# A change to a kernel

A Trainium2 kernel in raw Bass. Each change is traced through the code before it is run; then its result is given, and at the end why.

## The inputs

From the reference program:

~~~python
D_MODEL = 1024
BATCH = 1
SEQ = 512
DEPTH = 1
N_META = 16
GRID_W = 64
NA_WIN_ROWS = 8
NA_WIN_COLS = 16
NA_HEADS = 8
NA_HEAD_DIM = 64
NA_WIDTH = NA_HEADS * NA_HEAD_DIM
GLA_HEADS = 4
GLA_DK = 64
GLA_DV = 128
GLA_KW = GLA_HEADS * GLA_DK
GLA_VW = GLA_HEADS * GLA_DV
GLA_GATE_RANK = 16
GLA_GATE_TAU = 16.0
GLA_CHUNK = 64
MIX_WIDTH = NA_WIDTH + GLA_VW
IN_COLS = 3 * NA_WIDTH + 2 * GLA_KW + 2 * GLA_VW + 2 * GLA_GATE_RANK
D_FF = 2816
CONV_W = 3
RMS_EPS = 1e-6
N_HEADS = 8
HEAD_DIM = 64
ATTN_WIDTH = N_HEADS * HEAD_DIM
IDX_HEADS = 8
IDX_DIM = 64
TOPK_MAX = 256
Q_BLOCK = 128
CONV_CH = 512
CONV_WIDTH = 31
D_FF_2 = -(-8 * D_MODEL // (3 * 256)) * 256
N_MOD = 6
EPS = 1e-6
_drawn_inputs = setup_inputs
def setup_inputs(seed=0):
    out = dict(first_inputs(seed))
    for name, value in second_inputs(seed + 1).items():
        if name != "x":
            out[name + "_2"] = value
    return out
def setup_inputs(seed=0):
    import zlib
    import numpy as np
    out = dict(_drawn_inputs(seed))
    spreads = {}
    factors = {'ffn_conv_b': 3.201,
     'norm_mix_g_2': 8.0,
     'b_dw_2': 23.913,
     'conv_ln_g_2': 37.753,
     'conv_ln_b_2': 39.032,
     'norm_ffn_g_2': 8.0,
     'b_ada_2': 4.335,
     'norm_final_g_2': 7.697}
    for name, (base, spread) in spreads.items():
        noise = np.random.default_rng([zlib.crc32(name.encode()), seed]).standard_normal(out[name].shape)
        drawn = base * np.exp(spread * noise) if base else spread * noise
        out[name] = __import__('jax').numpy.asarray(drawn.astype(out[name].dtype))
    for name, factor in factors.items():
        out[name] = (out[name] * factor).astype(out[name].dtype)
    return out
~~~

## The kernel

This version passes the check below. Parts that the changes do not touch are left out, as marked.

~~~python
import numpy as np
import concourse.bass as bass
from concourse import mybir
from contextlib import ExitStack
F32 = mybir.dt.float32
F32R = mybir.dt.float32r
I32 = mybir.dt.int32
ALU = mybir.AluOpType
ACT = mybir.ActivationFunctionType
AX = mybir.AxisListType
P = 128
D = 1024
KD = D // P
SEQ = 512
META = 16
T = META + SEQ
EPS = 1e-6
GRID_W, GRID_R = 64, 8
NA_H, DH = 8, 64
GLA_H, DK, DV, CHUNK = 4, 64, 128, 64
# ... lines 21 to 27 left out
FT0 = 12
FT = T - FT0
TOPK = 128
TAKEN = -3e38
RING = 3
# ... lines 33 to 38 left out
VCOL = {}
_at = 0
for _n, _w in VECS:
    VCOL[_n] = _at
    _at += _w
NVEC = _at
# ... lines 45 to 48 left out
U0 = {}
_at = 0
for _n, _w in UNITS:
    U0[_n] = _at
    _at += _w
NUNIT = _at
T0 = {}
_at = 0
for _n, _w in UNITS:
    T0[_n] = _at
# ... lines 59 to 66 left out
def build(nc, wstream, ada, hT, vecs, consts, masks, scanm, bias, up, out):
    ctx = ExitStack()
    with ctx:
        def sb(name, shape, at, dt=F32):
            return nc.alloc_sbuf_tensor_at(name, shape, dt, offset=at)
# ... lines 72 to 79 left out
        uhi = sb("uhi", [P, KD, T], at, F32R); at += KD * T * 4
        ulo = sb("ulo", [P, KD, T], at, F32R); at += KD * T * 4
        raw = sb("raw", [P, RING, BLK * P], at); at += RING * BLK * P * 4
        whi = sb("whi", [P, RING, BLK * P], at, F32R); at += RING * BLK * P * 4
        wlo = sb("wlo", [P, RING, BLK * P], at, F32R); at += RING * BLK * P * 4
        vec = sb("vec", [P, NVEC], at); at += -(-4 * NVEC // 64) * 64
        ident = sb("ident", [P, P], at); at += 512
        ones = sb("ones", [P, P], at); at += 512
        one_col = sb("one_col", [P, 1], at); at += 64
        small = sb("small", [P, 160], at); at += 640
        A0 = -(-at // 64) * 64
        def arena(offset):
            return A0 + offset
        def v(name, k=0, n=1):
            return vec[:, VCOL[name] + k:VCOL[name] + k + n]
        csilu = small[:, 0:8]
        mod = small[:, 8:56]
        gm2 = small[:, 56:64]
        gf2 = small[:, 64:72]
        mx = small[:, 72:80]
# ... lines 100 to 107 stand in the diff
        qna = sb("qna", [P, 4, T], arena(o)); o += 8448
        kna = sb("kna", [P, 4, T], arena(o)); o += 8448
        vna = sb("vna", [P, 5, 512], arena(o)); o += 10240
        vglT = sb("vglT", [P, 4, T], arena(o - 10240))
        vgl = sb("vgl", [P, 5, 512], arena(o)); o += 10240
        sg = sb("sg", [P, 4, T], arena(o)); o += 8448
        biasn = sb("biasn", [P, NA_H, 48 * 8], arena(o)); o += 12288
        KEND = o
        kend = sb("kend", [P, 4, T], arena(o)); o += 8448
        QDEC = o
# ... lines 118 to 120 left out
        QGL = o
# ... lines 122 to 137 left out
        S = sb("S", [P, 2, NCHUNK, 2, DV], U_AT + 10240)
        Amat = sb("Amat", [P, 2, 512], U_AT + 28672)
        oT = sb("oT", [P, 4, T], arena(KEND))
        onaT = sb("onaT", [P, 4, T], arena(QDEC))
        gsq = sb("gsq", [P, GLA_H, T], U_AT)
        grs = sb("grs", [P, GLA_H, T], arena(KINV))
# ... lines 144 to 151 stand in the diff
        av = sb("av", [P, 3, FT + 4], arena(FB))
        ag = sb("ag", [P, 3, FT + 4], arena(FB + 6240))
        tv = sb("tv", [P, 3, SEQ], arena(FB + 12480))
        tg = sb("tg", [P, 3, SEQ], arena(FB + 18624))
        yf = sb("yf", [P, 3, SEQ], arena(FB + 24768))
        m1 = sb("m1", [P, KD, FT], arena(0))
# ... lines 158 to 199 left out
        G = ctx.enter_context(nc.psum_tensor("G", [P, 2, 2, 512], F32))
        B4 = ctx.enter_context(nc.psum_tensor("B4", [P, 4, 512], F32))
        def norm_halves(W):
            return (1, W) if W <= 512 else (2, W // 2)
        ROWS4 = [(0, META + SEQ // 2), (META + SEQ // 2, SEQ // 2)]
        NORMS = {"mix_pre": (0, T), "mix_post": (1, FT), "ffn_pre": (2, FT), "ffn_post": (3, SEQ),
# ... lines 206 to 211 stand in the diff
            return {"mix_pre": (sq1, ub1, rstd1), "ffn_post": (sq3, ub3, rstd3),
                    "mix2": (sq4, ub4, rstd4)}.get(norm, (sq2, ub2, rstd2))
        block = ctx.enter_context(nc.Block())
        @block.sync
        def _(sp):
            for k in range(KD):
                sp.dma_start(h[:, k, :], hT[:, k, :]).then_inc(s[f"h_in{k % 2}"], 16)
            sp.dma_start(vec[:, :], vecs).then_inc(s["vec_in"], 16)
# ... lines 220 to 225 left out
            for n in range(RING):
                load_unit(n, n, None)
            sp.dma_start(ident[:, :], consts[:, 0:P]).then_inc(s["ident_in"], 16)
# ... lines 229 to 231 left out
            sp.dma_start(biasn[:, :, :], bias).then_inc(s["bias_in"], 16)
# ... lines 233 to 244 left out
        def _(pool):
            pool.memset(one_col[:, :], 1.0).then_inc(s["one_col"], 1)
            pool.wait_ge(s["one_col"], 1)
            def split_unit(n, i, arrived):
                pool.wait_ge(s[f"unit_in{i}"], arrived)
                pool.tensor_tensor(whi[:, i, :], raw[:, i, :], one_col[:, 0:1].broadcast_to([P, BLK * P]),
                                   ALU.mult).then_inc(s["unit_hi"], 1)
# ... lines 252 to 256 left out
            with pool.Fori(1, NUNIT // RING) as i:
                for r in range(RING):
                    pool.wait_ge(s["unit_used"], RING * i + r - (RING - 1))
                    split_unit(RING * i + r, r, 16 * i + 16)
            for n in range(NUNIT // RING * RING, NUNIT):
                pool.wait_ge(s["unit_used"], n - (RING - 1))
                split_unit(n, n % RING, 16 * (n // RING) + 16)
        @block.tensor
        def _(pe):
            def sums(norm):
                r, W = NORMS[norm]
                nh, hw = norm_halves(W)
                if norm in ADDED:
                    pe.wait_ge(s["sq_added"], (KD - 1) * (ADDED.index(norm) + 1))
# ... lines 271 to 281 left out
            def split_ready(group, k):
                pe.wait_ge(s["ulo_done"], KD * SPLITS[group] + k + 1)
# ... lines 284 to 287 left out
            def product(dst, slot, blocks, hi, lo, off, W, first=True, last=True, ready=None, halves=None):
                nh, hw = norm_halves(W)
                halves = halves or [(x * hw, hw) for x in range(nh)]
                for i, (b, k) in enumerate(blocks):
                    if ready:
                        ready(k)
                    for j, (w, u) in enumerate(((whi, hi), (whi, lo), (wlo, hi))):
                        for x, (x0, xw) in enumerate(halves):
                            ins = pe.matmul(dst[:, x, 0:xw], w[:, slot, b * P:(b + 1) * P],
                                            u[:, k, off + x0:off + x0 + xw],
# ... lines 298 to 309 stand in the diff
            for name in ("z", "q_gl", "k_gl"):
                for i in range(dict(UNITS)[name]):
                    fm_tile(U0[name] + i, T0[name] + i, group="mix_pre" if name == "z" else None)
            pe.wait_ge(s["up_in"], 16)
            pe.wait_ge(s["evac_done"], T0["z"] + 1)
# ... lines 315 to 323 left out
            def by_token(sig, src, i, bank):
# ... lines 325 to 356 left out
            for i in range(NCHUNK - 1):
                for d, c in ((0, i), (1, NCHUNK - 1 - i)):
                    tile, p0, n, _t = chunk_place(c)
                    bank = 2 * (i % 2) + d
# ... lines 361 to 364 left out
                    for hh in range(GLA_H):
                        hp, par = hh // 2, hh % 2
# ... lines 367 to 370 left out
            def gla_scores(i):
# ... lines 372 to 374 left out
                for par in range(2):
                    bank = 2 * (i % 2) + par
# ... lines 377 to 413 left out
            for hh in range(GLA_H):
                pe.wait_ge(s["gsq_done"], hh + 1)
                for x in range(2):
                    bank = B4[:, 2 * (hh % 2) + x, 0:T // 2] if hh < 2 else G[:, hh % 2, x, 0:T // 2]
# ... lines 418 to 420 left out
            def na_scores(st):
                a, hp = st // 4, st % 4
                c0, W = na_window(a)
                if st >= 2:
                    pe.wait_ge(s["na_s"], st - 1)
                else:
                    pe.wait_ge(s["gln_done"], st + 1)
                for par in range(2):
                    bank = 2 * (st % 2) + par
# ... lines 430 to 436 left out
            def na_transposes(st):
# ... lines 438 to 442 left out
                for par in range(2):
                    pe.wait_ge(s["na_p"], 2 * st + par + 1)
                    for b in range(nb):
                        pe.transpose(G[:, 0, par, b * P:(b + 1) * P], sc[:, st % 3, par, b * P:(b + 1) * P], ident[:, :])
                    pe.transpose(G[0:META, 0, par, 384:512], sc[:, st % 3, par, 8 * W:8 * W + META], ident[:, :])\
                        .then_inc(s["na_t_ps"], 1)
            def na_values(st):
                a, hp = st // 4, st % 4
                c0, W = na_window(a)
                nb = W // 16
                for par in range(2):
                    hh = 2 * hp + par
                    pe.wait_ge(s["na_pt1" if par else "na_pt0"], st + 1)
                    if st % 4 == 0 and par == 0 and a >= 2:
                        pe.wait_ge(s["na_evac"], a - 1)
                    for b in range(nb):
                        pe.matmul(G[:, 1, a % 2, hh * DH:(hh + 1) * DH], pt[:, st % 2, par, b * P:(b + 1) * P],
                                  vna[:, c0 // 16 + b, hh * DH:(hh + 1) * DH], start=(b == 0), stop=False)
                    pe.matmul(G[:, 1, a % 2, hh * DH:(hh + 1) * DH], pt[0:META, st % 2, par, 384:512],
                              vna[0:META, 4, hh * DH:(hh + 1) * DH], start=False, stop=True)\
                        .then_inc(s["na_o_ps"], 1)
# ... lines 464 to 470 stand in the diff
                    na_scores(st)
                if st == 1:
                    pe.wait_ge(s["gln_done"], 4)
                if 1 <= st <= 16:
                    na_transposes(st - 1)
                if 2 <= st <= 17:
# ... lines 477 to 503 stand in the diff
                for half in range(2):
                    n = U0[name] + 2 * p + half
                    t = T0[name] + 2 * p + half
                    pe.wait_ge(s["unit_split"], n + 1)
                    pe.wait_ge(s["evac_done"], t - 1)
                    product(G[:, (T0[name] + half) % 2], (U0[name] + 2 * x + half) % RING, [(k, k) for k in range(KD)],
                            uhi, ulo, 0, W,
                            ready=(lambda k: split_ready(group, k)) if group and half == 0 else None)\
                        .then_inc(s["unit_used"], 1)
            def ffn_in(name, group, W):
                for p in range(4):
                    ffn_pair(name, p, p, group if p == 0 else None, W)
# ... lines 516 to 518 left out
            def ffn_out(name):
                pe.wait_ge(s["ylow_done"], JF * (1 if name == "ffn_out" else 2))
                with pe.Fori(0, KD // 2) as i:
                    for r in range(2):
                        for x in range(3):
                            pe.wait_ge(s["unit_split"], 6 * i + (U0[name] + 3 * r + x + 1))
# ... lines 525 to 643 left out
            for i in range(8):
# ... lines 645 to 649 left out
                product(G[:, t % 2], n % RING, [(k, k) for k in range(KD)], mh, ml, 0, SEQ,
                        ready=(lambda k: pe.wait_ge(s["ml_done"], k + 1)) if i == 0 else None)\
# ... lines 652 to 657 left out
        def _(act):
# ... lines 659 to 673 left out
            def root(norm):
                r, W = NORMS[norm]
                nh, hw = norm_halves(W)
                rstd = scratch(norm)[2]
# ... lines 678 to 681 left out
                act.activation(rstd[:, 0:W].rearrange("p (x w) -> p x w", x=nh), B4[:, 0:nh, 0:hw], ACT.Ln,
                               bias=v("eps"), scale=1.0 / D).then_inc(s["ln_done"], 1)
                act.wait_ge(s["ln_done"], r + 1)
                act.activation(rstd[:, 0:W], rstd[:, 0:W], ACT.Exp, scale=-0.5).then_inc(s["rstd_done"], 1)
            def high(group, norm, off, shift=None):
                W = NORMS[norm][1]
                for k in range(KD):
# ... lines 689 to 691 left out
                    else:
                        ins = act.activation(uhi[:, k, off:off + W], scratch(norm)[1][:, k % 2, 0:W], ACT.Identity,
                                             bias=shift(k))
# ... lines 695 to 715 left out
            def gate(j):
# ... lines 717 to 727 left out
                act.activation(dec[:, j, 1:NCHUNK], kend[:, j, ends[1]:ends[1] + CHUNK * (NCHUNK - 2) + 1:CHUNK], ACT.Exp,
                               scale=1.0 / 16)
# ... lines 730 to 745 left out
            def vgl_evac(i):
                n = P if i < 4 else META
                act.wait_ge(s["vgl_ps"], i + 1)
                act.activation(vgl[0:n, i, :], B4[0:n, i % 4, :], ACT.Copy).then_inc(s["vgl_done"], 1)
# ... lines 750 to 761 left out
            for i in range(5):
                n = P if i < 4 else META
                act.wait_ge(s["by_token_ps"], i + 1)
                act.activation(vna[0:n, i, :], B4[0:n, i % 4, :], ACT.Copy).then_inc(s["by_token_done"], 1)
            ln_and_exp()
            for i in range(5):
                n = P if i < 4 else META
                act.wait_ge(s["by_token_ps"], i + 6)
                if i == 0:
                    act.wait_ge(s["unit_used"], U0["g_gl"] + 4)
                act.activation(kendT[0:n, i, :], B4[0:n, (i + 5) % 4, :], ACT.Copy).then_inc(s["by_token_done"], 1)
# ... lines 773 to 780 left out
            for hh in range(GLA_H):
                act.activation(gsq[:, hh, :], oT[:, hh, :], ACT.Square).then_inc(s["gsq_done"], 1)
            for hh in range(GLA_H):
                act.wait_ge(s["gss_ps"], hh + 1)
                src = B4[:, 2 * (hh % 2):2 * (hh % 2) + 2, 0:T // 2] if hh < 2 else G[:, hh % 2, :, 0:T // 2]
                act.activation(grs[:, hh, :].rearrange("p (x w) -> p x w", x=2), src, ACT.Ln,
                               bias=v("eps"), scale=1.0 / DV).then_inc(s["gln_done"], 1)
            act.wait_ge(s["gln_done"], 4)
            act.activation(grs[:, :, :], grs[:, :, :], ACT.Exp, scale=-0.5).then_inc(s["grs_done"], 1)
            def na_exp(st):
# ... lines 791 to 793 left out
                if st % 4 == 0 and a >= 2:
                    act.wait_ge(s["na_rinv"], a - 1)
                for par in range(2):
                    hh = 2 * (st % 4) + par
                    act.activation(sc[:, st % 3, par, 0:8 * W + META], sc[:, st % 3, par, 0:8 * W + META], ACT.Exp,
                                   bias=nmx[:, 2 * (st % 3) + par:2 * (st % 3) + par + 1],
                                   accum_out=row_sum[:, a % 2, hh:hh + 1]).then_inc(s["na_p"], 1)
            def na_turned(a, n=P):
                act.wait_ge(s["na_turned"], a + 1)
                for f in range(4):
                    if a < 4:
                        dst = onaT[:, f, META:T].rearrange("p (r c) -> p c r", r=GRID_R)[:, 16 * a:16 * a + 16, :]
                        src = G[:, 1, a % 2, f * P:(f + 1) * P].rearrange("p (c r) -> p c r", r=GRID_R)
                    else:
                        dst, src = onaT[:, f, 0:META], G[:, 1, 0, f * P:f * P + n]
                    ins = act.activation(dst, src, ACT.Copy, scale=v("na_gain", f))
# ... lines 810 to 821 stand in the diff
                if st >= 2:
                    act.wait_ge(s["na_o_ps"], 2 * st - 3)
                act.activation(pt[:, st % 2, 0, 0:nb * P], G[:, 0, 0, 0:nb * P], ACT.Copy)
                act.activation(pt[0:META, st % 2, 0, 384:512], G[0:META, 0, 0, 384:512], ACT.Copy).then_inc(s["na_pt0"], 1)
            for st in range(21):
                if 1 <= st <= 16:
                    na_pt_evac(st - 1)
                if st < 16:
# ... lines 830 to 852 stand in the diff
                evac("w_o", i, m1[:, i, :], W=FT)
                act.wait_ge(s["evac_done"], t + 1)
                square("mix_post", i, m1[:, i, :])
            root("mix_post")
            squares("ffn_pre", lambda k: h[:, k, FT0:T], lambda k: act.wait_ge(s["h_done"], k + 1))
            root("ffn_pre")
            high("ffn_pre", "ffn_pre", 0)
            def ffn_evac(name, p, x, half, dst, func=ACT.Copy, W=FT):
                act.wait_ge(s["unit_used"], U0[name] + 2 * p + (half + 1))
                nh, hw = norm_halves(W)
                act.activation(dst.rearrange("p (x w) -> p x w", x=nh), G[:, (T0[name] + half) % 2, 0:nh, 0:hw], func)\
                    .then_inc(s["evac_done"], 1)
            def ffn_act(p, x, early):
                if not early:
                    act.wait_ge(s["conv_done"], 2 * p - 5)
                ffn_evac("ffn_in", p, x, 0, av[:, x, 0:FT])
# ... lines 869 to 885 left out
            for c in range(KD):
# ... lines 887 to 891 left out
                act.wait_ge(s["unit_used"], U0["ffn_out"] + 3 * c + 3)
                act.activation(m2[:, c, :], G[:, t % 2, 0, :], ACT.Copy).then_inc(s["evac_done"], 1)
# ... lines 894 to 897 left out
            act.activation(mod, B4[:, 3, 0:NMOD * KD], ACT.Copy).then_inc(s["mod_done"], 1)
            squares("mix2", lambda k: h[:, k, META:T], lambda k: act.wait_ge(s["h_done"], KD + k + 1))
# ... lines 900 to 913 left out
            for i in range(4):
                evac("q2", i, q2[:, i, :], W=SEQ)
                if i == 1:
                    act.wait_ge(s["wi2_ps"], 1)
                    act.activation(wi2[:, :, :], B4[:, 0, 0:32].rearrange("p (a n) -> p a n", a=4), ACT.Copy,
                                   scale=8 ** -0.5).then_inc(s["wi2_done"], 1)
# ... lines 920 to 960 left out
            def exp2(q):
# ... lines 962 to 965 left out
                act.activation(S2[:, q % 3, 0:P * (b + 1)], S2[:, q % 3, 0:P * (b + 1)], ACT.Exp,
                               bias=nmx[:, q % 3:q % 3 + 1], accum_out=row_sum[:, b % 2, hh:hh + 1]).then_inc(s["p2_done"], 1)
# ... lines 968 to 1006 left out
            def residual_tiles(name, per, scale, before, rt, norm):
                ln_and_exp()
                for c in range(KD):
                    t = T0[name] + c
                    act.wait_ge(s["unit_used"], U0[name] + per * (c + 1))
                    if c >= 2:
                        act.wait_ge(s["h_done"], before + c - 1)
                    act.activation(rt[:, c % 2, :], G[:, t % 2, 0, :], ACT.Copy, scale=scale(c)).then_inc(s["evac_done"], 1)
                    if c >= 1:
                        act.wait_ge(s["h_done"], before + c)
                        square(norm, c - 1, h[:, c - 1, META:T])
                act.wait_ge(s["h_done"], before + KD)
# ... lines 1019 to 1036 left out
        def _(dve):
            step = [0]
            def link(ins):
                step[0] += 1
                ins.then_inc(s["dve_step"], 1)
                dve.wait_ge(s["dve_step"], step[0])
            def normalise(norm, group, off, hoff, gain, shift=None):
                r, W = NORMS[norm]
                base = KD * SPLITS[group]
                ub, rstd = scratch(norm)[1], scratch(norm)[2]
                dve.wait_ge(s["rstd_done"], r + 1)
                for k in range(KD + 1):
                    if k < KD:
                        if k >= 2:
                            dve.wait_ge(s["ulo_done"], base + k - 1)
                        dve.scalar_tensor_tensor(ub[:, k % 2, 0:W], h[:, k, hoff:hoff + W], gain(k), rstd[:, 0:W],
                                                 ALU.mult, ALU.mult).then_inc(s["u_done"], 1)
                    if k >= 1:
                        q = k - 1
                        dve.wait_ge(s["uhi_done"], base + q + 1)
                        if shift is None:
                            ins = dve.tensor_tensor(ulo[:, q, off:off + W], ub[:, q % 2, 0:W],
                                                    uhi[:, q, off:off + W].bitcast(F32), ALU.subtract)
                        else:
                            ins = dve.scalar_tensor_tensor(ulo[:, q, off:off + W], ub[:, q % 2, 0:W], shift(q),
                                                           uhi[:, q, off:off + W].bitcast(F32), ALU.add, ALU.subtract)
                        ins.then_inc(s["ulo_done"], 1)
                dve.wait_ge(s["ulo_done"], base + KD)
            def add_square(norm, k):
                r, W = NORMS[norm]
                sq, _ub, acc = scratch(norm)
                before = (KD - 1) * ADDED.index(norm)
                dve.wait_ge(s["sq_done"], KD * r + k + 1)
                if k >= 2:
                    dve.wait_ge(s["sq_added"], before + k - 1)
                dve.tensor_tensor(acc[:, 0:W], sq[:, 0, 0:W] if k == 1 else acc[:, 0:W], sq[:, k % 2, 0:W], ALU.add)\
                   .then_inc(s["sq_added"], 1)
            def add_normed(norm, m, gain, hoff, count):
# ... lines 1075 to 1085 stand in the diff
                b, hp, fwd = j % 2, j % 2, j < 2
                dve.wait_ge(s["gate_ps"], j + 1)
                dve.tensor_scalar(tx[:, b, :].rearrange("p (x w) -> p x w", x=2), B4[:, 2 * b:2 * b + 2, 0:T // 2],
                                  v("gate_bias", j), None, ALU.add).then_inc(s["gate_x"], 1)
                dve.wait_ge(s["gate_ln"], j + 1)
                link(dve.scalar_tensor_tensor(tx[:, b, :], tx[:, b, :], 0.0, te[:, b, :], ALU.min, ALU.subtract))
                flip = slice(None) if fwd else slice(None, None, -1)
                dve.tensor_tensor_scan(kend[:, j, flip], scan_keep[:, j // 2, flip], tx[:, b, flip], 0.0,
                                       ALU.mult, ALU.add).then_inc(s["gate_b"], 1)
# ... lines 1095 to 1097 left out
                dve.scalar_tensor_tensor(qdec[:, j, :], qgl[:, hp, :], DK ** -0.5, te[:, b, :], ALU.mult, ALU.mult)\
# ... lines 1099 to 1104 left out
                dve.tensor_tensor(tx[:, b, 0:META], kend[:, j, e0:e0 + 1].broadcast_to([P, META]), kend[:, j, 0:META],
                                  ALU.subtract).then_inc(s["gate_b"], 1)
                dve.wait_ge(s["gate_eb"], 2 * j + 2)
                dve.tensor_tensor(kinv[:, j, :], kgl[:, hp, :], te[:, b, :], ALU.mult).then_inc(s["gate_used"], 1)
                dve.wait_ge(s["gate_ed"], j + 1)
                dve.tensor_tensor(kend[:, j, :], kgl[:, hp, :], tx[:, b, :], ALU.mult).then_inc(s["kend_done"], 1)
            dve.wait_ge(s["unit_used"], U0["g_gl"] + 4)
# ... lines 1112 to 1139 left out
            def gla_out():
                dve.wait_ge(s["evac_done"], T0["g_gl"] + 4)
                dve.wait_ge(s["grs_done"], 1)
                for hh in range(GLA_H):
                    link(dve.scalar_tensor_tensor(oT[:, hh, :], oT[:, hh, :], v("gla_gain"), grs[:, hh, :],
                                                  ALU.mult, ALU.mult))
                    dve.tensor_tensor(oT[:, hh, :], oT[:, hh, :], sg[:, hh, :], ALU.mult).then_inc(s["ogl_out"], 1)
            dve.wait_ge(s["bias_in"], 16)
            dve.wait_ge(s["wmask_in"], 16)
            def na_soft(st):
                a, hp = st // 4, st % 4
# ... lines 1151 to 1153 left out
                bank = 2 * (st % 2)
                dve.wait_ge(s["na_s_ps"], st + 1)
                if st >= 3:
                    dve.wait_ge(s["na_t_ps"], 2 * (st - 2))
                dve.scalar_tensor_tensor(sc[:, b, :, 0:8 * W], B4[:, bank:bank + 2, 0:8 * W], DH ** -0.5,
                                         biasn[:, 2 * hp:2 * hp + 2, 8 * w0:8 * (w0 + W)], ALU.mult, ALU.add)
                dve.tensor_scalar(sc[:, b, :, 8 * W:8 * W + META], B4[:, bank:bank + 2, 8 * W:8 * W + META],
                                  DH ** -0.5, None, ALU.mult).then_inc(s["na_s"], 1)
                dve.wait_ge(s["na_s"], st + 1)
                for par in range(2):
                    x = sc[:, b, par, 0:8 * W].rearrange("p (w r) -> p w r", r=8)
                    last = dve.tensor_tensor(x, x, wmask[:, a, 0:W].unsqueeze(2).broadcast_to([P, W, 8]), ALU.add)
                link(last)
                link(dve.tensor_reduce(mx[:, 0:2], sc[:, b, :, 0:8 * W + META], AX.X, ALU.max))
                dve.tensor_scalar(nmx[:, 2 * b:2 * b + 2], mx[:, 0:2], -1.0, None, ALU.mult).then_inc(s["na_nmx"], 1)
            def na_pt_copy(st):
                nb = na_window(st // 4)[1] // 16
                dve.wait_ge(s["na_t_ps"], 2 * st + 2)
                if st >= 2:
                    dve.wait_ge(s["na_o_ps"], 2 * st - 2)
                dve.tensor_copy(pt[:, st % 2, 1, 0:nb * P], G[:, 0, 1, 0:nb * P])
                dve.tensor_copy(pt[0:META, st % 2, 1, 384:512], G[0:META, 0, 1, 384:512]).then_inc(s["na_pt1"], 1)
            def na_divide(a, n=P):
                if a < 4:
                    dve.wait_ge(s["na_p"], 8 * (a + 1))
# ... lines 1179 to 1193 stand in the diff
                if 1 <= st <= 16:
                    na_pt_copy(st - 1)
                if st == 1:
                    gla_out()
                if 6 <= st <= 18 and st % 4 == 2:
# ... lines 1199 to 1221 stand in the diff
            normalise("ffn_pre", "ffn_pre", 0, FT0, lambda k: v("ffn_pre", k))
            dve.memset(av[:, :, FT:FT + 1], 0.0)
            link(dve.memset(ag[:, :, FT:FT + 1], 0.0))
            def conv3(p, x, half, early):
                src, dst = ((av, tv), (ag, tg))[half]
                w = lambda k: vec[:, bass.ds(VCOL["cw"] + 44 * k + half + 2 * p, 1)]
                taps = [src[:, x, META - FT0 - 1 + k:META - FT0 - 1 + k + SEQ] for k in range(3)]
# ... lines 1229 to 1231 left out
                dve.tensor_scalar(dst[:, x, :], taps[0], w(0), vec[:, bass.ds(VCOL["cb"] + half + 2 * p, 1)],
                                  ALU.mult, ALU.add).then_inc(s["conv_step"], 1)
                dve.wait_ge(s["conv_step"], 4 * p + (2 * half + 1))
                dve.scalar_tensor_tensor(dst[:, x, :], taps[1], w(1), dst[:, x, :], ALU.mult, ALU.add)\
# ... lines 1236 to 1239 left out
            def gated(p, x, before):
                dve.tensor_tensor(yf[:, x, :], tv[:, x, :], tg[:, x, :], ALU.mult).then_inc(s["yf_done"], 1)
# ... lines 1242 to 1257 left out
            for m in range(NMOD * KD):
# ... lines 1259 to 1263 left out
                else:
                    dve.wait_ge(s["ada_used"], m - NMOD + 1)
                    ins = dve.scalar_tensor_tensor(acc, ada_in[:, m % ADA_RING, :], csilu[:, k:k + 1], acc,
# ... lines 1267 to 1274 left out
            dve.scalar_tensor_tensor(gf2, mod[:, 32:40], 1.0, v("ffn2", 0, 8), ALU.add, ALU.mult).then_inc(s["modv_done"], 1)
# ... lines 1276 to 1278 left out
            for j in range(4):
                dve.wait_ge(s["evac_done"], T0["u2"] + 2 * j + 2)
                x = z2[:, j, CONV_W - 1:CONV_W - 1 + SEQ]
                dve.tensor_tensor(x, x, sgm[:, j % 2, :], ALU.mult).then_inc(s["z_done"], 1)
# ... lines 1283 to 1297 left out
            def scx(b):
                first = (0, 0, 256, 640)[b]
# ... lines 1300 to 1302 left out
            for b in range(1, 4):
                for j in range(8):
# ... lines 1305 to 1309 left out
                    else:
                        ins = dve.scalar_tensor_tensor(scx(b), r, w, scx(b), ALU.mult, ALU.add)
# ... lines 1312 to 1391 left out
                    dve.tensor_tensor(h[:, c, META:T], h[:, c, META:T], rt[:, c % 2, :], ALU.add).then_inc(s["h_done"], 1)
# ... lines 1393 to 1428 left out
def layout(x):
# ... lines 1430 to 1464 left out
    ident = np.eye(P, dtype=np.float32)
    onesm = np.ones((P, P), np.float32)
    wmask = np.zeros((P, 4, 48), np.float32)
    for a in range(4):
        lo, W = na_window(a)
        c, key = 16 * a + p // 8, lo + np.arange(W)
        first = np.clip(c - 8, 0, GRID_W - 16)
# ... lines 1472 to 1483 left out
    bias = np.zeros((P, NA_H, 48, 8), np.float32)
    for q in range(P):
        bias[q] = rpb[:, 7 - q % 8:15 - q % 8, 15 - q // 8:63 - q // 8].transpose(0, 2, 1)
    bias = bias.reshape(P, NA_H, 384)
# ... lines 1488 to 1504 left out
~~~

## The check

Each version is built for the chip and then run in the instruction-level simulator with its race detector on. The run must end, and the outputs must be finite and agree with the reference within bounds. A version can fail by a data race, a semaphore race, a deadlock, NaN or inf, wrong values, a read of memory that it has not written, or a refusal by the build. The simulator fills memory that was never written with NaN and refuses most reads of bytes that still belong to an earlier tile.

## Change 1, to the kernel above

~~~diff
--- before.py
+++ after.py
@@ -100,8 +100,8 @@
         nmx = small[:, 80:88]
         rs = small[:, 88:96]
         rinv = small[:, 96:104]
-        ssn = small[:, 104:105]
-        rstdn = small[:, 105:106]
+        na_ssum = small[:, 104:106]
+        na_rstd = small[:, 106:108]
         top8 = small[:, 112:120]
         row_sum = small[:, 120:136].rearrange("p (b h) -> p b h", b=2)
         o = 0
@@ -144,8 +144,8 @@
         sc = sb("sc", [P, 3, 2, 400], arena(QGL))
         vT = sb("vT", [P, 4, T], arena(TX))
         pt = sb("pt", [P, 2, 2, 512], arena(QGL + 9600))
-        otok = sb("otok", [P, 512], arena(QGL + 17792))
-        osq = sb("osq", [P, 512], arena(QGL + 19840))
+        otok = sb("otok", [P, 2, 512], arena(QGL + 17792))
+        osq = sb("osq", [P, 512], arena(QGL + 21888))
         yhi = sb("yhi", [P, JF, SEQ], arena(0), F32R)
         ylo = sb("ylo", [P, JF, SEQ], arena(45056), F32R)
         FB = 90112
@@ -206,6 +206,7 @@
                  "mix2": (4, SEQ), "ffn2": (5, SEQ), "final": (6, SEQ)}
         ADDED = ("mix_post", "ffn_post", "ffn2", "final")
         SPLITS = {"mix_pre": 0, "mix": 1, "ffn_pre": 2, "mix2": 3, "ffn2": 4}
+        GLA_FIRST = (4, 5, 6, 7, 0, 1, 2, 3)
         def unadded(norm):
             return sum(1 for n, (r, _w) in NORMS.items() if n not in ADDED and r < NORMS[norm][0])
         def scratch(norm):
@@ -298,12 +299,12 @@
                                             start=(first and i == 0 and j == 0),
                                             stop=(last and i == len(blocks) - 1 and j == 2))
                 return ins
-            def fm_tile(n, t, off=0, W=T, group=None, halves=None):
+            def fm_tile(n, t, off=0, W=T, group=None, halves=None, order=range(KD)):
                 unit_ready(n)
                 if t >= 2:
                     tile_free(t)
-                product(G[:, t % 2], n % RING, [(k, k) for k in range(KD)], uhi, ulo, off, W,
-                        ready=(lambda k: split_ready(group, k)) if group else None, halves=halves)\
+                product(G[:, t % 2], n % RING, [(k, k) for k in order], uhi, ulo, off, W,
+                        ready=(lambda k: split_ready(group, order.index(k))) if group else None, halves=halves)\
                     .then_inc(s["unit_used"], 1)
             pe.wait_ge(s["ones_in"], 16)
             sums("mix_pre")
@@ -464,7 +465,7 @@
             def na_turn(a, n=P):
                 pe.wait_ge(s["na_otok"], a + 1)
                 for f in range(4):
-                    last = pe.transpose(G[:, 1, a % 2, f * P:f * P + n], otok[0:n, f * P:(f + 1) * P], ident[0:n, 0:n])
+                    last = pe.transpose(G[:, 1, a % 2, f * P:f * P + n], otok[0:n, a % 2, f * P:(f + 1) * P], ident[0:n, 0:n])
                 last.then_inc(s["na_turned"], 1)
             for st in range(21):
                 if st < 16:
@@ -477,27 +478,32 @@
                     na_values(st - 2)
                 if st >= 8 and st % 4 == 0:
                     na_turn(st // 4 - 2)
-            pe.wait_ge(s["na_s"], 16)
-            for par in range(2):
-                for hp in range(4):
-                    last = pe.matmul(B4[0:META, par, hp * META:(hp + 1) * META], qna[par * DH:(par + 1) * DH, hp, 0:META],
-                                     kna[par * DH:(par + 1) * DH, hp, 0:META], start=True, stop=True)
-            last.then_inc(s["meta_s_ps"], 1)
-            pe.wait_ge(s["meta_e"], 1)
-            for hh in range(NA_H):
-                last = pe.transpose(B4[0:META, 2, hh * META:(hh + 1) * META], sc[0:META, 0, 0, hh * META:(hh + 1) * META],
-                                    ident[0:META, 0:META])
-            last.then_inc(s["meta_t_ps"], 1)
-            pe.wait_ge(s["meta_pt"], 1)
-            pe.wait_ge(s["na_evac"], 3)
-            for hh in range(NA_H):
-                i = 4 * (hh % 2) + hh // 2
-                last = pe.matmul(G[0:META, 1, 0, hh * DH:(hh + 1) * DH], pt[0:META, 0, 0, i * META:(i + 1) * META],
-                                 vna[0:META, 4, hh * DH:(hh + 1) * DH], start=True, stop=True)
-            last.then_inc(s["na_o_ps"], 1)
+                if st == 16:
+                    pe.wait_ge(s["na_s"], 15)
+                    for par in range(2):
+                        for hp in range(4):
+                            last = pe.matmul(B4[0:META, par, hp * META:(hp + 1) * META],
+                                             qna[par * DH:(par + 1) * DH, hp, 0:META],
+                                             kna[par * DH:(par + 1) * DH, hp, 0:META], start=True, stop=True)
+                    last.then_inc(s["meta_s_ps"], 1)
+                if st == 17:
+                    pe.wait_ge(s["meta_e"], 1)
+                    pe.wait_ge(s["na_s"], 16)
+                    for hh in range(NA_H):
+                        last = pe.transpose(B4[0:META, 2, hh * META:(hh + 1) * META],
+                                            sc[0:META, 1, 0, hh * META:(hh + 1) * META], ident[0:META, 0:META])
+                    last.then_inc(s["meta_t_ps"], 1)
+                if st == 18:
+                    pe.wait_ge(s["meta_pt"], 1)
+                    pe.wait_ge(s["na_evac"], 3)
+                    for hh in range(NA_H):
+                        i = 4 * (hh % 2) + hh // 2
+                        last = pe.matmul(G[0:META, 1, 0, hh * DH:(hh + 1) * DH], pt[0:META, 0, 0, i * META:(i + 1) * META],
+                                         vna[0:META, 4, hh * DH:(hh + 1) * DH], start=True, stop=True)
+                    last.then_inc(s["na_o_ps"], 1)
             na_turn(4, META)
             for i in range(8):
-                fm_tile(U0["w_o"] + i, T0["w_o"] + i, FT0, FT, group="mix" if i == 0 else None)
+                fm_tile(U0["w_o"] + i, T0["w_o"] + i, FT0, FT, group="mix" if i == 0 else None, order=GLA_FIRST)
             sums("mix_post")
             sums("ffn_pre")
             def ffn_pair(name, p, x, group=None, W=FT):
@@ -810,12 +816,16 @@
                 ins.then_inc(s["na_evac"], 1)
             def na_root(a, n=P):
                 act.wait_ge(s["na_o_scaled"], a + 1)
-                act.activation(osq[0:n], otok[0:n], ACT.Square, accum_out=ssn[0:n]).then_inc(s["na_ss"], 1)
+                if a >= 2:
+                    act.wait_ge(s["na_otok"], a - 1)
+                if a >= 1:
+                    act.wait_ge(s["na_ss"], a)
+                act.activation(osq[0:n], otok[0:n, a % 2, :], ACT.Square, accum_out=na_ssum[0:n, a % 2:a % 2 + 1]).then_inc(s["na_ss"], 1)
                 act.wait_ge(s["na_ss"], a + 1)
-                act.activation(rstdn[0:n], ssn[0:n], ACT.Ln, bias=vec[0:n, VCOL["eps"]:VCOL["eps"] + 1],
+                act.activation(na_rstd[0:n, a % 2:a % 2 + 1], na_ssum[0:n, a % 2:a % 2 + 1], ACT.Ln, bias=vec[0:n, VCOL["eps"]:VCOL["eps"] + 1],
                                scale=1.0 / 512).then_inc(s["na_ln"], 1)
                 act.wait_ge(s["na_ln"], a + 1)
-                act.activation(rstdn[0:n], rstdn[0:n], ACT.Exp, scale=-0.5).then_inc(s["na_rstd"], 1)
+                act.activation(na_rstd[0:n, a % 2:a % 2 + 1], na_rstd[0:n, a % 2:a % 2 + 1], ACT.Exp, scale=-0.5).then_inc(s["na_rstd"], 1)
             def na_pt_evac(st):
                 nb = na_window(st // 4)[1] // 16
                 act.wait_ge(s["na_t_ps"], 2 * st + 1)
@@ -830,23 +840,24 @@
                     na_exp(st)
                 if 6 <= st <= 18 and st % 4 == 2:
                     na_root(st // 4 - 1)
+                if st == 16:
+                    act.wait_ge(s["meta_s"], 1)
+                    act.activation(sc[0:META, 1, 0, 0:P], sc[0:META, 1, 0, 0:P], ACT.Exp).then_inc(s["meta_e"], 1)
+                if st == 17:
+                    act.wait_ge(s["meta_t_ps"], 1)
+                    act.activation(pt[0:META, 0, 0, 0:P], B4[0:META, 2, 0:P], ACT.Copy).then_inc(s["meta_pt"], 1)
+                if st == 19:
+                    na_root(4, META)
                 if st >= 8 and st % 4 == 0:
                     na_turned(st // 4 - 2)
-            act.wait_ge(s["meta_s"], 1)
-            act.activation(sc[0:META, 0, 0, 0:P], sc[0:META, 0, 0, 0:P], ACT.Exp).then_inc(s["meta_e"], 1)
-            act.wait_ge(s["meta_t_ps"], 1)
-            act.activation(pt[0:META, 0, 0, 0:P], B4[0:META, 2, 0:P], ACT.Copy).then_inc(s["meta_pt"], 1)
-            na_root(4, META)
+                if st == 12:
+                    for k in range(4):
+                        act.wait_ge(s["ogl_out"], k + 1)
+                        act.activation(uhi[:, 4 + k, :], oT[:, k, :], ACT.Copy).then_inc(s["uhi_done"], 1)
             na_turned(4, META)
-            for k in range(KD):
-                if k < 4:
-                    src = onaT[:, k, :]
-                else:
-                    act.wait_ge(s["ogl_out"], k - 3)
-                    src = oT[:, k - 4, :]
-                if k == 0:
-                    act.wait_ge(s["na_evac"], 5)
-                act.activation(uhi[:, k, :], src, ACT.Copy).then_inc(s["uhi_done"], 1)
+            act.wait_ge(s["na_evac"], 5)
+            for k in range(4):
+                act.activation(uhi[:, k, :], onaT[:, k, :], ACT.Copy).then_inc(s["uhi_done"], 1)
             ln_and_exp()
             for i in range(8):
                 t = T0["w_o"] + i
@@ -1075,11 +1086,17 @@
                 r, W = NORMS[norm]
                 ub, rstd = scratch(norm)[1], scratch(norm)[2]
                 dve.wait_ge(s["rstd_done"], r + 1)
-                for k in range(KD):
-                    link(dve.scalar_tensor_tensor(ub[:, k % 2, 0:W], m[:, k, 0:W], gain(k), rstd[:, 0:W],
-                                                  ALU.mult, ALU.mult))
-                    dve.tensor_tensor(h[:, k, hoff:hoff + W], h[:, k, hoff:hoff + W], ub[:, k % 2, 0:W], ALU.add)\
-                       .then_inc(s["h_done"], 1)
+                for k in range(KD + 1):
+                    if k < KD:
+                        if k >= 2:
+                            dve.wait_ge(s["h_done"], count + k - 1)
+                        dve.scalar_tensor_tensor(ub[:, k % 2, 0:W], m[:, k, 0:W], gain(k), rstd[:, 0:W],
+                                                 ALU.mult, ALU.mult).then_inc(s["normed"], 1)
+                    if k >= 1:
+                        q = k - 1
+                        dve.wait_ge(s["normed"], count + q + 1)
+                        dve.tensor_tensor(h[:, q, hoff:hoff + W], h[:, q, hoff:hoff + W], ub[:, q % 2, 0:W], ALU.add)\
+                           .then_inc(s["h_done"], 1)
             normalise("mix_pre", "mix_pre", 0, 0, lambda k: v("mix_pre", k))
             dve.wait_ge(s["gla_in"], 16)
             for j in range(4):
@@ -1179,15 +1196,21 @@
                 dve.reciprocal(rinv[0:n], row_sum[0:n, a % 2, :]).then_inc(s["na_rinv"], 1)
                 dve.wait_ge(s["na_rinv"], a + 1)
                 dve.wait_ge(s["na_o_ps"], 8 * (a + 1) if a < 4 else 33)
-                if a >= 1:
-                    dve.wait_ge(s["na_turned"], a)
-                dve.tensor_tensor(otok[0:n].rearrange("p (h e) -> p h e", h=NA_H),
+                if a >= 2:
+                    dve.wait_ge(s["na_turned"], a - 1)
+                dve.tensor_tensor(otok[0:n, a % 2, :].rearrange("p (h e) -> p h e", h=NA_H),
                                   G[0:n, 1, a % 2, :].rearrange("p (h e) -> p h e", h=NA_H),
                                   rinv[0:n].unsqueeze(2).broadcast_to([n, NA_H, DH]), ALU.mult)\
                    .then_inc(s["na_o_scaled"], 1)
             def na_norm(a, n=P):
                 dve.wait_ge(s["na_rstd"], a + 1)
-                dve.tensor_scalar(otok[0:n], otok[0:n], rstdn[0:n], None, ALU.mult).then_inc(s["na_otok"], 1)
+                dve.tensor_scalar(otok[0:n, a % 2, :], otok[0:n, a % 2, :], na_rstd[0:n, a % 2:a % 2 + 1], None, ALU.mult).then_inc(s["na_otok"], 1)
+            def split_mix(src, first):
+                for q in range(first, first + 4):
+                    k = GLA_FIRST[q]
+                    dve.wait_ge(s["uhi_done"], KD * SPLITS["mix"] + q + 1)
+                    dve.tensor_tensor(ulo[:, k, :], src[:, k % 4, :], uhi[:, k, :].bitcast(F32), ALU.subtract)\
+                       .then_inc(s["ulo_done"], 1)
             for st in range(20):
                 if st < 16:
                     na_soft(st)
@@ -1199,23 +1222,23 @@
                     na_divide(st // 4 - 1)
                 if st >= 7 and st % 4 == 3:
                     na_norm(st // 4 - 1)
-            dve.wait_ge(s["meta_s_ps"], 1)
-            dve.wait_ge(s["na_t_ps"], 32)
-            ms = sc[0:META, 0, 0, 0:P].rearrange("p (h k) -> p h k", h=NA_H)
-            link(dve.tensor_scalar(sc[0:META, 0, 0, 0:P].rearrange("p (a n) -> p a n", a=2), B4[0:META, 0:2, 0:64],
-                                   DH ** -0.5, None, ALU.mult))
-            link(dve.tensor_reduce(mx[0:META], ms, AX.X, ALU.max))
-            dve.tensor_tensor(ms, ms, mx[0:META].unsqueeze(2).broadcast_to([META, NA_H, META]), ALU.subtract)\
-               .then_inc(s["meta_s"], 1)
-            dve.wait_ge(s["meta_e"], 1)
-            link(dve.tensor_reduce(row_sum[0:META, 0, :].rearrange("p (b a) -> p a b", a=2), ms.rearrange("p (a b) k -> p a b k", a=2),
-                                   AX.X, ALU.add))
-            na_divide(4, META)
+                if st == 12:
+                    split_mix(oT, 0)
+                if st == 16:
+                    dve.wait_ge(s["meta_s_ps"], 1)
+                    ms = sc[0:META, 1, 0, 0:P].rearrange("p (h k) -> p h k", h=NA_H)
+                    link(dve.tensor_scalar(sc[0:META, 1, 0, 0:P].rearrange("p (a n) -> p a n", a=2), B4[0:META, 0:2, 0:64],
+                                           DH ** -0.5, None, ALU.mult))
+                    link(dve.tensor_reduce(mx[0:META], ms, AX.X, ALU.max))
+                    dve.tensor_tensor(ms, ms, mx[0:META].unsqueeze(2).broadcast_to([META, NA_H, META]), ALU.subtract)\
+                       .then_inc(s["meta_s"], 1)
+                if st == 18:
+                    dve.wait_ge(s["meta_e"], 1)
+                    link(dve.tensor_reduce(row_sum[0:META, 0, :].rearrange("p (b a) -> p a b", a=2),
+                                           ms.rearrange("p (a b) k -> p a b k", a=2), AX.X, ALU.add))
+                    na_divide(4, META)
             na_norm(4, META)
-            for k in range(KD):
-                dve.wait_ge(s["uhi_done"], KD * SPLITS["mix"] + k + 1)
-                src = onaT[:, k, :] if k < 4 else oT[:, k - 4, :]
-                dve.tensor_tensor(ulo[:, k, :], src, uhi[:, k, :].bitcast(F32), ALU.subtract).then_inc(s["ulo_done"], 1)
+            split_mix(onaT, 4)
             for k in range(1, KD):
                 add_square("mix_post", k)
             add_normed("mix_post", m1, lambda k: v("mix_post", k), FT0, 0)
~~~

### Trace

1. Hunks in order.
- `small`: `na_ssum` takes columns 104:106 and `na_rstd` 106:108, below `top8` at 112.
- `otok` becomes [P,2,512] at QGL+17792, ending at 21888. `osq` moves to QGL+21888, ending at 23936.
- `GLA_FIRST` is added, and `fm_tile` gains `order`.
- `na_turn` reads `otok[.., a % 2, ..]`.
- PE: the meta scores, transposes and values move into loop trips 16, 17 and 18. The w_o tiles use `order=GLA_FIRST`.
- ACT: `na_root` is double-buffered. The meta exp, copy and root move to trips 16, 17 and 19. The copy of `oT` to `uhi[4..7]` moves to trip 12, and `onaT` is now last.
- DVE: `add_normed` is pipelined with `s["normed"]`. `otok` is double-buffered, `split_mix` is added, and the meta steps move to trips 16 and 18, in `sc` slot 1.

2. `add_normed`: is `ub` reused too early? Trip k=2 waits `h_done` ≥ count+1, which is the add of q=0, the last reader of `ub` slot 0. The add waits `normed` ≥ count+q+1, so it sees its own product. With count 0 the waits run 1 to 8. The code that creates the semaphores is left out, so `normed` cannot be checked there.

3. `otok` slots. `na_divide(2)` writes slot 0 after `na_turned` ≥ 1, meaning turn 0 has read it. `na_divide(4)` waits `na_turned` ≥ 3, meaning turn 2. `na_root(2)` overwrites `na_ssum` column 0 and `na_rstd` column 0. Its wait `na_otok` ≥ 1 says that norm 0 has read `na_rstd`. `osq` is covered by `na_ss` ≥ a. What lies at QGL+21888 is in left-out lines.

4. Meta scores in PE trip 16: are B4 banks 0 and 1 free? `na_scores(14)` used banks 0 and 1, and `na_s` ≥ 15 means `na_soft(14)` has read them. `na_soft(15)` reads banks 2 and 3. The transposes into bank 2 wait `na_s` ≥ 16. No bank clashes here.

5. Meta in `sc` slot 1: the last use is st=13, transposed in PE trip 14. The removed `na_t_ps` ≥ 32 wait needs a substitute. DVE trip 16 runs `na_pt_copy(15)` first, which waits `na_t_ps` ≥ 2*15+2 = 32, so the slot is free.

6. Meta `pt` slot 0, par 0: `na_values(14)` in PE trip 16 is its last reader. ACT writes after `meta_t_ps`, raised in PE trip 17. Matmuls complete in program order, as the Trainium skill's page on TensorE states, so that read has finished. The meta values write `G[0:META,1,0]` after `na_evac` ≥ 3, which is the evacuation of a=2 from that bank.

7. `rinv` and `row_sum`: `na_divide(4)` follows `na_divide(3)` in DVE trip 18. Between the product that reads `rinv` and the new reciprocal stands a `link`ed reduce, whose wait follows that product in the strict FIFO queue. `row_sum` half 0 last served a=2, while a=3 uses half 1.

8. Could the new placement deadlock? DVE 16 needs `meta_s_ps` from PE 16, which needs `na_otok` 3 (DVE 15) and `na_s` 15. ACT 16 needs `meta_s`. PE 17 needs `meta_e`, and ACT 17 needs `meta_t_ps`. PE 18 needs `meta_pt`, and DVE 18 needs `na_o_ps` 33 from PE 18. ACT 18 needs `na_o_scaled` 4, ACT 19 needs 5, and both come from DVE 18. There is no cycle.

9. Trip 12: ACT raises `uhi_done` to 9..12 for k = 4..7, and `split_mix(oT, 0)` waits for 9..12 and raises `ulo_done` to 9..12. `uhi[4..7]` covers memory used by `S`, whose visible use precedes `oT`, `gsq` and `ogl_out`. Other tensors in that region are in left-out lines. The value mapping in `fm_tile` agrees: k=4 has index 0, k=0 has index 4.

10. What else did the old first wait of w_o provide? Before, tile 0 started with k=0, waiting `ulo_done` ≥ 9. That followed `uhi_done` ≥ 9, which followed `act.wait_ge(s["na_evac"], 5)`. So PE wrote G only after ACT had finished all of `na_turned`. Now the first block is k=4, `ulo_done` ≥ 9, reached in trip 12. PE may start tile 0 immediately after issuing `na_turn(4, META)`.

11. Which half of G does tile 0 write? It is `G[:, t % 2]` with t = T0["w_o"]. The printed order begins z, q_gl, k_gl. The input projection is 3104 columns: z (2*16 = 32 columns) is one unit, q_gl and k_gl 2 each, v_gl 4, three NA sets 12, g_gl 4. That is 25 tiles before w_o. The z unit starts the table with `group="mix_pre"`, and `T0["g_gl"] + 4` closes the projections. The UNITS table and the T0 increment are left out, but `vT` and `vglT` ([P,4,T]) indicate that the v tiles are feature-major tiles too. Hence t = 25, odd, and tile 0 writes `G[:, 1, 0, 0:258]` and `G[:, 1, 1, 0:258]`.

12. Who still uses `G[:, 1]`? `na_turned(4)` on ACT reads `G[:, 1, 0, f*P:f*P+n]` after `na_turned` ≥ 5, raised by the last transpose just before tile 0. `na_turned(3)`, in ACT trip 20, reads `G[:, 1, 1]`. PE reaches `na_turn(4)` on `na_otok` 5, whose chain is ACT `na_root(4)` in trip 19, before trip 20. Neither read is ordered before the first matmul.

13. Does another wait close it? `tile_free(25)` has its body left out. The matching form in `ffn_pair` is `evac_done` ≥ t-1 = 24, met already when `gla_out` waited for `T0["g_gl"] + 4`. `unit_ready` concerns weights. The wait for k=0, `ulo_done` ≥ 13, does imply `na_evac` 5, but it comes after four k blocks, 24 matmuls, have been written into G. It protects tile 1, not tile 0.

14. Effect: ACT reads bank `G[:,1,0]` while PE writes it with `start=True`. It is both an unordered write over unread bytes and a bank collision, which the Trainium skill's PSUM page says the hardware does not arbitrate.

15. Weighing: the meta relocation and the double buffers close. The reordered first w_o tile lost the ordering against `na_turned(3)` and `na_turned(4)`, on every schedule given the odd tile number. An even T0["w_o"], or a `tile_free` that waits `na_evac`, would spare it. Wrong `onaT` values could follow, but the race detector should meet the unordered PSUM access first. The forecast is a data race.

Verdict before the run: it fails with a data race (chance of passing: 14 in 100).

### Result

The version failed with a data race.

~~~text
PsumBankConflict: PSUM bank conflict (core 0): Activation READ(G) and the earlier PE WRITE(G) both use PSUM bank 2, partitions 0-31, and nothing orders them: the earlier instruction is PE instruction #1821 and engine Activation is only synchronized with PE instructions through #1820.
Prior Instruction I-2356 :  PE Matmult wait:S[ulo_done]>=9 out=[dt.float32@G_set+1024:[[2048, 128], [1, 258]]] in=[dt.float32r@uhi_50_set+2124:[[4224, 128], [1, 258]], dt.float32r@whi_53_set+1536:[[3072, 128], [1, 128]]] start_tensor_calc=True stop_tensor_calc=False tile_size=(128, 128) tile_position=(0, 0) 
Current Instruction I-6753 : ACT Activation wait:S[na_turned]>=5 out=[dt.float32@onaT_87_set:[[2112, 128], [1, 16]]] in=[dt.float32@G_set+1024:[[2048, 128], [1, 16]], 0, dt.float32@vec_55_set+8:[[434, 128], [1, 1]], 0] func=ActivationFunctionType.Copy 
~~~

## Trying a fix

Steps 10 to 12 found it: ACT I-6753, waiting `na_turned` ≥ 5, reads bank 2; PE I-2356, waiting only `ulo_done` ≥ 9, writes it. Tile 0 needs `na_evac` ≥ 5 after `na_turn(4, META)`, covering both pending `na_turned` reads. `GLA_FIRST` can stay.

~~~diff
--- before.py
+++ after.py
@@ -503,4 +503,5 @@
                     last.then_inc(s["na_o_ps"], 1)
             na_turn(4, META)
+            pe.wait_ge(s["na_evac"], 5)
             for i in range(8):
                 fm_tile(U0["w_o"] + i, T0["w_o"] + i, FT0, FT, group="mix" if i == 0 else None, order=GLA_FIRST)
~~~

ACT raises `na_evac` once per `na_turned` call, so count 5 follows its reads of both banks in `G[:, 1]`. Its fifth call needs only the transposes that PE issues before the new wait, so no cycle arises. The GLA blocks can still precede the splits of `onaT`. The remaining risk is a later fault in `add_normed` or an overlay in left-out lines; the visible counts agree, which makes a pass likely. Chance of passing: 88 in 100.

The patched version passed the check.

The pass confirms that `pe.wait_ge(s["na_evac"], 5)` cures the fault and closes no cycle; the patched version was not run on a chip. The try's "waiting only" is false: `unit_ready(n)` and `tile_free(t)` also stand before that matmul. No more order is added than tile 0's two banks need. It gives up only the overlap of tile 0's GLA blocks with the last `na_turned` reads. The same wait could stand in the w_o loop at `i == 0`.

## Why change 1 failed

PSUM may not be written by one engine while another reads the same bank in the same 32-partition quadrant with no order between them; the simulator's message reports such a pair in bank 2, partitions 0-31. Before the change, the first operand of w_o tile 0 came from `onaT`, behind ACT's `act.wait_ge(s["na_evac"], 5)`, so its split also protected the bank.

A chip would be exposed too. The Trainium skill's PSUM page says such a collision is not arbitrated, ends with status 1004 and gives colliding reads wrong data. Not run on a chip.

The trace in hindsight. The forecast was right, by the true cause. Steps 10 to 13 decided it: the lost `na_evac` 5 order, the odd tile number, and 4*3*2 = 24 matmuls before the k=0 wait.

Step 13 is false in "It protects tile 1, not tile 0": tile 1 has an even t and writes `G[:, 0]`, which no `na_turned` reads, so nothing there needed protection.

Step 11 inferred 1+2+2+4+12+4 = 25 tiles without the UNITS table. Bank 2 confirms the odd parity; slot 1 agrees with 25 % 3. Step 13 guessed the body of `tile_free`; the result shows it gave no order. Step 12's other pair, `na_turned(3)` reading `G[:, 1, 1]`, is not named by the message; the code leaves it unordered too, and the patched version orders it by the same wait, since ACT runs that call before `na_turned(4)`.

To carry over. When the accumulation order of a product is changed, check what the old first operand's wait also guaranteed: here it kept the first matmul off a PSUM bank that ACT had yet to read.
